# Modulated transformer layer with HGRN and retention heads, then mixture of experts

A Trainium2 kernel in Tile, and a series of changes to it. Each change is traced through the code, then its result is given.

The kernel normalises eight 128-token tiles of `x`, builds the shift and scale from `c` and `w_ada`, runs HGRN and retention heads, and then routes tokens through experts block by block. Large SBUF tiles share the tag `s` with 18 slots, and PSUM is split into the tags `pp` and `pc` with four banks each. Matrix operands are split into a high and a low `float32r` part, and `PASSES` adds three products per pair. In the expert loop `fetch` gathers token rows through `gixs`, `xT_of` transposes them, `moe_gu` multiplies, and `moe_down` scatters with addition into `ax_s`. Semaphores follow from the traced reads and writes, and inside `manual_schedule` the listed engines keep the order of the code.

## The inputs

The reference program's inputs, by name, type and shape:

~~~text
x: float32 [1, 1024, 1024]
c: float32 [1, 1024]
positions: int32 [1, 1024]
w_ada: float32 [1, 1024, 6144]
b_ada: float32 [1, 6144]
w_in: float32 [1, 1024, 4096]
w_out: float32 [1, 1024, 1024]
hgrn_lb: float32 [2, 512]
hgrn_norm_w: float32 [1, 512]
ret_norm_w: float32 [1, 512]
post_ln1_w: float32 [1, 1024]
post_ln1_b: float32 [1, 1024]
w_rg: float32 [1, 1024, 4]
b_rg: float32 [1, 4]
w_re: float32 [1, 1024, 32]
b_re: float32 [1, 32]
w_gate: float32 [1, 32, 1024, 512]
w_up: float32 [1, 32, 1024, 512]
w_down: float32 [1, 32, 512, 1024]
post_ln2_w: float32 [1, 1024]
post_ln2_b: float32 [1, 1024]
~~~

## The kernel

This version passes the check below. Parts that the changes do not touch are left out, as marked.

~~~python
import math
from contextlib import ExitStack
from itertools import zip_longest
import concourse.bass as bass
import concourse.tile as tile
from concourse import mybir
from concourse._compat import with_exitstack
from concourse.masks import make_identity
FT = mybir.dt.float32
FR = mybir.dt.float32r
BF = mybir.dt.bfloat16
I32 = mybir.dt.int32
AF = mybir.ActivationFunctionType
OP = mybir.AluOpType
AX = mybir.AxisListType
LNEXP = "natural_log_exp_and_others"
NSTAT = 3
ROOM = ((1, (128, 128)), (2, (128, 64)), (5, (128,)), (6, (96,)), (7, (64,)), (8, (48,)))
DFIRST, DSTEP = 5, 6
AHEAD = 3
LOADS = ((24, 14), (10 ** 6, 11))
U0 = 9
NPE = 6
# ... lines 24 to 30 left out
):
    nc = tc.nc
    T = x.shape[1]
    D = x.shape[2]
    NT = T // 128
    KT = D // 128
    NE = w_gate.shape[1]
    NG = 4
    EPG = NE // NG
    ALPHA = 2.0 ** 0.25
    EPS = 1e-5
    C = 128
    DK = 128
    lgam = [math.log(1.0 - 2.0 ** (-5.0 - h)) for h in range(4)]
    consts = ctx.enter_context(tc.tile_pool(name="consts", bufs=1))
    dram = ctx.enter_context(tc.tile_pool(name="dram", bufs=1, space=bass.MemoryType.DRAM))
    psum = ctx.enter_context(tc.tile_pool(name="psum", bufs=1, space=bass.MemoryType.PSUM))
    big = ctx.enter_context(tc.tile_pool(name="big", bufs=1))
    def stile(dt, name):
        return big.tile([128, 2048], dt, name=name, tag="s", bufs=18)
    def pp(name="pp"):
        return psum.tile([128, 512], FT, name=name, tag="pp", bufs=4)
    def pc(name="pc"):
        return psum.tile([128, 512], FT, name=name, tag="pc", bufs=4)
    mod_s = dram.tile([4, D], FT, name="mod_s")
    o_s = [dram.tile([T // 2, D], FT, name=f"o_s{i}") for i in range(2)]
    h_s = dram.tile([T, D], FT, name="h_s")
    ax_s = dram.tile([T, D], FT, name="ax_s")
    x2 = x.rearrange("b t d -> (b t) d")
    out2 = out.rearrange("b t d -> (b t) d")
    def bcast_row(ap1d, n):
        return bass.AP(tensor=ap1d.tensor, offset=ap1d.offset, ap=[[0, 128], [1, n]])
    ident = consts.tile([128, 128], FT, name="ident")
    make_identity(nc, ident)
    jp = consts.tile([128, 128], FT, name="jp")
    nc.gpsimd.iota(jp, pattern=[[1, 128]], base=0, channel_multiplier=-1,
                   allow_small_or_imprecise_dtypes=True)
    pcol = consts.tile([128, 1], FT, name="pcol")
    nc.gpsimd.iota(pcol, pattern=[[0, 1]], base=0, channel_multiplier=1,
                   allow_small_or_imprecise_dtypes=True)
    causal = consts.tile([128, 128], FT, name="causal")
    nc.vector.tensor_scalar(causal, jp, 0.0, None, op0=OP.is_ge)
    ones = consts.tile([128, 128], FT, name="ones")
    nc.vector.memset(ones, 1.0)
    eps_c = consts.tile([128, 1], FT, name="eps_c")
    nc.vector.memset(eps_c, EPS)
    xg0 = consts.tile([128, D], FT, name="xg0")
    ogl = xg0.rearrange("p (b c e) -> p b c e", b=2, c=4)
    accx = ctx.enter_context(ExitStack())
    accp = accx.enter_context(tc.tile_pool(name="accp", bufs=1))
    small = accp.tile([32, 128], FT, name="small")
    ccol = accp.tile([128, KT], FT, name="ccol")
    nc.scalar.dma_start(ccol, c.rearrange("b (p k) -> (b p) k", k=KT))
    nc.scalar.dma_start(small[0:8, :], hgrn_lb.rearrange("l (h p) -> (l h) p", p=128))
    nc.scalar.dma_start(small[8:12, :], hgrn_norm_w.rearrange("l (h p) -> (l h) p", p=128))
    nc.scalar.dma_start(small[12:16, :], ret_norm_w.rearrange("l (h p) -> (l h) p", p=128))
    nc.scalar.dma_start(small[16:32, :], b_ada[0, 0:2 * D].rearrange("(j p) -> j p", p=128))
    csig = accp.tile([128, KT], FT, name="csig")
    nc.scalar.preload_act_table_set(LNEXP)
    def c_silu():
        nc.scalar.activation(csig, ccol, AF.Exp, scale=-1.0)
        nc.vector.tensor_scalar(csig, csig, 1.0, None, op0=OP.add)
        nc.vector.reciprocal(csig, csig)
        nc.vector.tensor_mul(csig, csig, ccol)
    cols = consts.tile([128, 32], FT, name="cols")
    ps = pc()
    nc.tensor.transpose(ps[:, :32], small, ident[:32, :32])
    nc.vector.tensor_copy(cols, ps[:, :32])
    nw = cols[:, 8:16]
    lbt = accp.tile([128, 4, 4], FT, name="lbt")
    nc.vector.tensor_max(lbt[:, 0, :], cols[:, 0:4], cols[:, 4:8])
    nc.vector.tensor_sub(lbt[:, 1, :], cols[:, 0:4], lbt[:, 0, :])
    nc.vector.tensor_sub(lbt[:, 2, :], cols[:, 4:8], lbt[:, 0, :])
    nc.scalar.activation(lbt[:, 1:3, :], lbt[:, 1:3, :], AF.Exp)
    nc.vector.tensor_add(lbt[:, 0, :], lbt[:, 1, :], lbt[:, 2, :])
    nc.vector.reciprocal(lbt[:, 3, :], lbt[:, 0, :])
    lb = accp.tile([128, 4], FT, name="lb")
    omlb = accp.tile([128, 4], FT, name="omlb")
    nc.vector.tensor_mul(lb, lbt[:, 1, :], lbt[:, 3, :])
    nc.vector.tensor_scalar(omlb, lb, -1.0, 1.0, op0=OP.mult, op1=OP.add)
    retm = accp.tile([128, 4, 128], FT, name="retm")
    qrow = accp.tile([128, 4, 128], FT, name="qrow")
    kcol = accp.tile([128, 4], FT, name="kcol")
    mcol = accp.tile([128, 4], FT, name="mcol")
    trow = accp.tile([128, 128], FT, name="trow")
    nc.gpsimd.iota(trow, pattern=[[1, 128]], base=1, channel_multiplier=0,
                   allow_small_or_imprecise_dtypes=True)
    lgb = accp.tile([128, 3, 4], FT, name="lgb")
# ... lines 119 to 123 left out
    def ada_acc(j):
        acc = accp.tile([128, D], FT, name="acc", tag="acc", bufs=1)
        nc.gpsimd.memset(acc, 0.0)
        nc.gpsimd.dma_start(acc[0:1, :], b_ada[0:1, j * D:(j + 1) * D])
        for q in range(4):
# ... lines 129 to 131 left out
            for i in range(2):
                nc.vector.scalar_tensor_tensor(acc, wv[:, i, :], csig[:, 2 * q + i:2 * q + i + 1], acc,
                                               op0=OP.mult, op1=OP.add)
        return acc
    def ada_row(j, acc, add):
        row = acc[0:1, :]
        for s in range(2):
            ps = pc()
            nc.tensor.matmul(ps[0:1, :], ones[:, 0:1], acc[:, s * 512:(s + 1) * 512], start=True, stop=True)
            nc.vector.tensor_scalar(row[:, s * 512:(s + 1) * 512], ps[0:1, :], add, None, op0=OP.add)
        nc.gpsimd.dma_start(mod_s[j - 2:j - 1, :], row)
    sh1 = accp.tile([128, KT], FT, name="sh1")
    sc1 = accp.tile([128, KT], FT, name="sc1")
    xin = [stile(FT, f"xin{i}").rearrange("p (n d) -> p n d", n=2) for i in range(NT // 2)]
    def xv(n):
        return xin[n // 2][:, n % 2, :]
    wad = {}
    def ada_load(kp, j):
        w = stile(FT, "wada")
        wad[kp, j] = w.rearrange("p (k e) -> p k e", k=KT)
        nc.sync.dma_start(wad[kp, j], wada_v[:, :, j * D + kp * 256:j * D + (kp + 1) * 256])
    for n in range(NT):
        nc.sync.dma_start(xv(n), x2[n * 128:(n + 1) * 128, :])
    ada_load(0, 1)
    ada_load(0, 0)
    mv = accp.tile([128, NT, 2], FT, name="mv")
    rstd = accp.tile([128, NT], FT, name="rstd")
    nmr = accp.tile([128, NT], FT, name="nmr")
    def ln_stats(st_pool, src, mv_out):
        st = st_pool.tile([128, 2, 6], FT, name="st", tag="st", bufs=3)
        for s in range(2):
            nc.vector.bn_stats(st[:, s, :], src[:, s * 512:(s + 1) * 512])
        nc.vector.bn_aggr(mv_out, st.rearrange("p a b -> p (a b)"))
    def rstd_of(dst, var, scale=1.0):
        nc.scalar.activation(dst, var, AF.Ln, bias=eps_c[:dst.shape[0]], scale=scale)
        nc.scalar.activation(dst, dst, AF.Exp, scale=-0.5)
    def x_stats(n):
        ln_stats(accp, xv(n), mv[:, n, :])
    def x_norm(n):
        s = slice(n, n + 2)
        rstd_of(rstd[:, s], mv[:, s, 1])
        nc.vector.scalar_tensor_tensor(nmr[:, s], mv[:, s, 0], -1.0, rstd[:, s], op0=OP.mult, op1=OP.mult)
        for i in (n, n + 1):
            nc.scalar.activation(xv(i), xv(i), AF.Identity, bias=nmr[:, i:i + 1], scale=rstd[:, i:i + 1])
    win_v = w_in[0].rearrange("(k p) e -> p k e", p=128)
    PASSES = ((0, 0), (0, 1), (1, 0))
    def split(raw, name, eng=nc.vector):
        hi, lo = stile(FR, name + "h"), stile(FR, name + "l")
        nc.scalar.activation(hi, raw, AF.Copy)
        eng.tensor_tensor(lo, raw, hi.bitcast(FT), op=OP.subtract)
        return hi, lo
    later = []
    def granule(col0, col1, eng=nc.vector):
        raw = stile(FT, "wraw")
        rv = raw.rearrange("p (k i e) -> p k i e", k=KT, i=2)
        for i, c0 in enumerate((col0, col1)):
            nc.sync.dma_start(rv[:, :, i, :], win_v[:, :, c0:c0 + 128])
        if eng is None:
            g = stile(FR, "gwh"), stile(FR, "gwl")
            later.append((g, raw))
        else:
            g = split(raw, "gw", eng)
        return [t.rearrange("p (k i e) -> p k i e", k=KT, i=2) for t in g]
# ... lines 195 to 215 left out
    def hX(half, a, kt):
        key = half, a, kt // 4
        if key not in hs_t:
            hs_t[key] = stile(FR, "h%d%d%d" % key).rearrange("p (k t) -> p k t", k=4)
        return hs_t[key][:, kt % 4, :]
    pre = {}
    with tc.tile_pool(name="pA", bufs=1) as pA:
        bcol = cols[:, 16:32]
        acs, aps = {}, {}
        for i in (1, 0):
            for half in range(2):
                pre[i, half] = pp()
        def ada_first(kp, j):
            if kp == 4:
                return
            ac2 = pA.tile([128, 2, 256], FT, name=f"acs{j}", tag=f"acs{j}", bufs=2)
            for i in range(2):
                nc.scalar.activation(ac2[:, i, :], wad[kp, j][:, i, :], AF.Copy, scale=csig[:, i:i + 1])
            acs[kp, j] = ac2
        def ada_sum(kp, j, ks):
# ... lines 236 to 238 left out
            for i in ks:
                nc.vector.scalar_tensor_tensor(ac2[:, i % 2, :], wad[kp, j][:, i, :], csig[:, i:i + 1],
                                               ac2[:, i % 2, :], op0=OP.mult, op1=OP.add)
            if ks[-1] == KT - 1:
                nc.vector.tensor_add(ac2[:, 0, :], ac2[:, 0, :], ac2[:, 1, :])
        def ada_mm(kp, j):
            if kp == 4:
                return
            if j == 1:
                aps[kp] = pc()
            for q in range(2):
                nc.tensor.matmul(aps[kp][:, 2 * j + q:2 * j + q + 1], acs[kp, j][:, 0, q * 128:(q + 1) * 128],
                                 ones[:, 0:1], start=True, stop=True)
        def ada_start(j):
            pr = pA.tile([128, 4, 256], FT, name="pr", tag="pr", bufs=2)
            w = wad[0, j]
            for i in range(4):
                nc.scalar.activation(pr[:, i, :], w[:, i, :], AF.Copy, scale=csig[:, i:i + 1])
            for i in range(4):
                nc.vector.scalar_tensor_tensor(pr[:, i, :], w[:, 4 + i, :], csig[:, 4 + i:5 + i], pr[:, i, :],
                                               op0=OP.mult, op1=OP.add)
            nc.vector.tensor_add(pr[:, 0:2, :], pr[:, 0:2, :], pr[:, 2:4, :])
            if j == 1:
                aps[0] = pc()
            for q in range(2):
                for i in range(2):
                    nc.tensor.matmul(aps[0][:, 2 * j + q:2 * j + q + 1], pr[:, i, q * 128:(q + 1) * 128],
                                     ones[:, 0:1], start=(i == 0), stop=(i == 1))
        def ada_cols(kp):
            if kp == 4:
                return
            k2 = slice(2 * kp, 2 * kp + 2)
            nc.vector.tensor_add(sh1[:, k2], aps[kp][:, 0:2], bcol[:, k2])
            nc.vector.scalar_tensor_tensor(sc1[:, k2], aps[kp][:, 2:4], 1.0, bcol[:, KT + 2 * kp:KT + 2 * kp + 2],
                                           op0=OP.add, op1=OP.add)
        def h_turn(kt, half):
            ps = pc()
            for n in range(4):
                nc.tensor.transpose(ps[:, n * 128:(n + 1) * 128], xv(4 * half + n)[:, kt * 128:(kt + 1) * 128], ident)
            return ps
        def h_tile(kt, half, ps):
            v = pA.tile([128, 512], FT, name="v", tag="v", bufs=3)
            nc.scalar.activation(v, ps, AF.Identity, bias=sh1[:, kt:kt + 1], scale=sc1[:, kt:kt + 1])
            nc.scalar.activation(hX(half, 0, kt), v, AF.Copy)
            nc.vector.tensor_sub(hX(half, 1, kt), v, hX(half, 0, kt).bitcast(FT))
        def h_prod(kt, i):
            for half in range(2):
                for m, (wa, xa) in enumerate(PASSES):
                    nc.tensor.matmul(pre[i, half], g0[wa][:, kt, i, :], hX(half, xa, kt),
                                     start=(kt == 0 and m == 0), stop=(kt == KT - 1 and m == 2))
        with tc.manual_schedule(engines={mybir.EngineType.Activation, mybir.EngineType.DVE,
                                         mybir.EngineType.Pool, mybir.EngineType.PE}):
            for n in range(NT):
                x_stats(n)
                if n == 1:
                    c_silu()
                if n > 1 and n % 2 == 0:
                    x_norm(n - 2)
            g0 = granule(0, 512, None)
            gt0, raw0 = later[0]
            for kp in range(1, 4):
                for j in (1, 0):
                    ada_load(kp, j)
            ada_start(1)
            half_of = [slice(0, 1024), slice(1024, 2048)]
            x_norm(6)
            ps0 = [h_turn(0, half) for half in range(2)]
            ada_start(0)
            nc.scalar.activation(gt0[0][:, half_of[0]], raw0[:, half_of[0]], AF.Copy)
            ada_cols(0)
            for half in range(2):
                h_tile(0, half, ps0[half])
            def g0_low(i):
                nc.vector.tensor_sub(gt0[1][:, half_of[i]], raw0[:, half_of[i]], gt0[0][:, half_of[i]].bitcast(FT))
            g0_low(0)
            ada_first(1, 1)
            ada_sum(1, 1, range(2, KT))
            for kt in range(KT):
                kp, j = kt // 2 + 1, 1 - kt % 2
                sp = (kp, 0) if j else (kp + 1, 1)
                if kp == 4:
                    sp = (4, 0)
                if not j:
                    ada_cols(kp)
                more = kt < KT - 1
                ps = [h_turn(kt + 1, half) for half in range(2)] if more else []
                ada_first(*sp)
                ada_sum(*sp, range(2, 5))
                if more:
                    h_tile(kt + 1, 0, ps[0])
                ada_sum(*sp, range(5, KT))
                if more:
                    h_tile(kt + 1, 1, ps[1])
                if kt == 0:
                    nc.scalar.activation(gt0[0][:, half_of[1]], raw0[:, half_of[1]], AF.Copy)
                if kt == 1:
                    g0_low(1)
# ... lines 336 to 341 left out
    with tc.tile_pool(name="pB", bufs=1) as pB:
        def t512(tag, bufs=1, dt=FT):
            return pB.tile([128, 512], dt, name=tag, tag=tag, bufs=bufs)
        def c4(ap):
            return ap.rearrange("p (c t) -> p c t", c=4)
        cosT = pB.tile([128, T], FT, name="cosT", tag="cosT", bufs=1)
        sinT = pB.tile([128, T], FT, name="sinT", tag="sinT", bufs=1)
        aT = []
        for i in range(2):
            a = pB.tile([128, 4, 128], FT, name=f"aT{i}", tag=f"aT{i}", bufs=1)
            nc.gpsimd.memset(a, 0.0)
            aT.append(a)
        def out_tile(u):
            if u["hh"] == 7:
                return ogl[:, u["half"]]
            return pB.tile([128, 4, 128], FT, name="og", tag="og", bufs=2)
        def store_og(og, half, hh):
            if hh == 7:
                return
            dst = o_s[half][:, hh * 128:(hh + 1) * 128].rearrange("(c p) e -> p c e", p=128)
            nc.gpsimd.dma_start(dst, og)
# ... lines 363 to 368 left out
        def rope_tables():
            fr = accp.tile([1, 128], FT, name="fr", tag="fr", bufs=1)
# ... lines 371 to 374 left out
            frc = accp.tile([128, 1], FT, name="frc")
# ... lines 376 to 378 left out
            sgn = accp.tile([128, 1], FT, name="sgn")
            nc.gpsimd.memset(sgn[0:64, :], 1.0)
            nc.gpsimd.memset(sgn[64:128, :], -1.0)
            TWO_PI = 2.0 * math.pi
            MAGIC = 1.5 * 2.0 ** 23
# ... lines 384 to 395 left out
        def rope_sin(sgn):
            nc.scalar.activation(cosT, sinT, AF.Sin, scale=0.5)
            nc.scalar.activation(sinT, sinT, AF.Sin, scale=sgn)
            nc.vector.tensor_mul(cosT, cosT, cosT)
            nc.vector.tensor_scalar(cosT, cosT, -2.0, 1.0, op0=OP.mult, op1=OP.add)
        def ln_exp_table():
            nc.scalar.preload_act_table_set(LNEXP)
# ... lines 403 to 408 left out
        def hgrn_q(u):
            pq = pre[0, u["half"]] if u["hh"] == 0 else proj_t(u["gqk"], 0, u["half"])
            u["qp"] = t512("qp", 2)
            nc.scalar.activation(u["qp"], pq, AF.Sigmoid)
            nc.vector.tensor_mul(u["qp"], u["qp"], pq)
        def vg_part(u, cp):
            if cp == 0:
                u["v"] = pB.tile([128, 4, 128], FT, name="v", tag="v", bufs=2)
                u["gs"] = pB.tile([128, 4, 128], FT, name="gs", tag="gs", bufs=2)
# ... lines 418 to 422 left out
        def hgrn_exp(u):
# ... lines 424 to 431 left out
            bs = pB.tile([128, 3, 4], FT, name="bs", tag="bs", bufs=2)
# ... lines 433 to 440 left out
            ebl = pB.tile([128, 4], FT, name="ebl", tag="ebl", bufs=2)
# ... lines 442 to 444 left out
            u["bs"], u["ebl"] = bs, ebl
        def k_tok(u, scale):
            ps = pc()
            n = 3 if u["half"] == 1 else 4
# ... lines 449 to 466 left out
        def mix(u):
# ... lines 468 to 476 left out
            for cc in range(4):
                sl = slice(cc * 128, (cc + 1) * 128)
                first = half == 0 and cc == 0
                S = st.get("S")
                if hgrn and not first:
                    U = pB.tile([128, 128], FT, name="U", tag="SU", bufs=7)
# ... lines 483 to 488 left out
                Sn = pB.tile([128, 128], FT, name="S", tag="SU", bufs=7)
                if hgrn:
                    if first:
                        nc.scalar.activation(Sn, pkv[:, sl], AF.Copy, scale=u["ebl"][:, cc:cc + 1])
                    else:
                        kvs = pB.tile([128, 128], FT, name="kvs", tag="kvs", bufs=2)
# ... lines 495 to 512 left out
        def hgrn_sq(u):
            u["og"] = out_tile(u)
            u["ss"] = pB.tile([128, 4], FT, name="ss", tag="ss", bufs=2)
            nc.scalar.activation(u["og"], u["po"], AF.Square)
            nc.vector.tensor_reduce(u["ss"], u["og"], axis=AX.X, op=OP.add)
# ... lines 518 to 545 left out
        def ret_stats(u):
            st6 = pB.tile([128, 4, 6], FT, name="st6", tag="st6", bufs=2)
            u["mv"] = pB.tile([128, 4, 2], FT, name="mv4", tag="mv4", bufs=2)
# ... lines 549 to 551 left out
        def ret_out(u):
            og = out_tile(u)
            rs = pB.tile([128, 4], FT, name="ss", tag="ss", bufs=2)
# ... lines 555 to 561 left out
        def parts(u):
            if u["hh"] < 4:
                return (hgrn_z, hgrn_q, hgrn_exp), (hgrn_scores, mix, hgrn_sq, hgrn_out)
            return ((lambda w: ret_part(w, 1, "kp")), (lambda w: ret_part(w, 0, "qp")), None), \
                   (ret_scores, mix, ret_stats, ret_out)
        grs = {0: [g0, None]}
        def load_head(hh, k):
            base = 0 if hh < 4 else 2048
            c0 = base + 128 * (hh % 4) + (1024 if k else 0)
            grs.setdefault(hh, [None, None])[k] = granule(c0, c0 + 512)
# ... lines 572 to 588 left out
        def oT_tile(i):
            return stile(FR, f"oT{i}").rearrange("p (a k t) -> p a k t", a=2, k=KT)
# ... lines 591 to 604 left out
        with tc.manual_schedule(engines={mybir.EngineType.Activation}):
            for n in range(17):
# ... lines 607 to 647 left out
                if n == 13:
                    g1row = accp.tile([128, D], FT, name="g1row", tag="acc", bufs=1)
# ... lines 650 to 667 left out
    lgp = ctx.enter_context(tc.tile_pool(name="lgp", bufs=1, reuse_waits="tile"))
    NV = NT * NE
    def rpl(name, shape, dt=FT):
        return lgp.tile(shape, dt, name=name)
# ... lines 672 to 677 left out
    ROW = [rpl(f"row{i}", [128, NT, 128], BF) for i in range(2)]
# ... lines 679 to 704 left out
    eid = lgp.tile([1, NE], I32, name="eid")
    class Stream:
        def __init__(self):
            self.seq, self.at, self.raw, self.hl, self.reg = [], {}, [], [], {}
            for b in range(NE + 1):
                for m, p in ((0, b), (1, b), (2, b - 1)):
                    if 0 <= p < NE:
                        self.at[p, m] = len(self.seq)
                        self.seq += [(p, m, 0), (p, m, 1)]
        def load(self, k, dma=nc.sync):
            while len(self.raw) <= min(k, len(self.seq) - 1):
                b, m, i = self.seq[len(self.raw)]
                e = order[b]
                if e >= NSTAT:
                    if b not in self.reg:
                        self.reg[b] = nc.values_load(eid[0:1, e:e + 1], engines=[mybir.EngineType.SP],
                                                     min_val=0, max_val=NE - 1)
                    e = self.reg[b]
                raw = stile(FT, "mraw")
                dma.dma_start(raw, wstat[m][bass.ds(e, 1), :, i, :].rearrange("o p d -> (o p) d"))
                self.raw.append(raw)
        def split(self, k, eng=nc.vector):
            while len(self.hl) <= min(k, len(self.seq) - 1):
                self.load(len(self.hl))
                k1 = len(self.hl)
                pool = self.seq[k1][1:] == (0, 0) and self.seq[k1][0] > 3
                self.hl.append(split(self.raw[k1], "gm", nc.gpsimd if pool else eng))
        def use(self, b, m, i):
            return self.hl[self.at[b, m] + i]
        def done(self, b, m, i):
            k = self.at[b, m] + i
            self.split(k + 1 + AHEAD)
            self.load(k + next(a for last, a in LOADS if k < last))
    stream = Stream()
# ... lines 739 to 741 left out
    M = [rpl(f"M{i}", [128, NT, NG, EPG]) for i in range(2)]
# ... lines 743 to 746 left out
    def gate_parts(r, dst, src):
        nc.vector.tensor_copy(dst[0], src)
        nc.vector.tensor_sub(r, src, dst[0])
        nc.vector.tensor_copy(dst[1], r)
        nc.vector.tensor_sub(r, r, dst[1])
        nc.vector.tensor_copy(dst[2], r)
    def match(Pm, io, v, c0, c1):
        for c in range(c0, c1):
            nc.vector.tensor_scalar(Pm[:, c, :], io[:, :Pm.shape[2]], v[:, c], None, op0=OP.is_equal)
    def slots(dst, Pm, inf, n=0, N=NT):
        for cc in range(NT):
            nc.tensor.matmul(dst, Pm[:, cc, :], inf[:, cc], start=(n + cc == 0), stop=(n + cc == N - 1))
    def tokens_at(gix, hi, lo):
        nc.vector.scalar_tensor_tensor(gix, hi, 4096.0, lo, op0=OP.add, op1=OP.add)
    def gather(gix, xg):
        nc.gpsimd.indirect_dma_start(
            out=xg, out_offset=None, in_=h_s[:, :],
            in_offset=bass.IndirectOffsetOnAxis(ap=gix, axis=0),
            bounds_check=T - 1, oob_is_err=False)
    def table(dst, fact, o0, o1):
        for i in range(2):
            for c in range(NT):
                nc.tensor.matmul(dst, ROW[i][:, c, :], fact[i][:, c, :, o0:o1],
                                 start=(i + c == 0), stop=(i == 1 and c == NT - 1))
    def rank_of(c0, c1, prk):
        cs = slice(c0, c1)
        n = c1 - c0
        tm = [pC.tile([128, n, NE], FT, name=f"tm{i}", tag=("pm", "rem")[i], bufs=1) for i in range(2)]
# ... lines 775 to 782 left out
    def row_of(i, cs):
        n = cs.stop - cs.start
        nc.vector.tensor_tensor(ROW[i][:, cs], iob[:, None, :].to_broadcast([128, n, 128]),
                                rank[i][:, cs].unsqueeze(2).to_broadcast([128, n, 128]), op=OP.is_equal)
    def facts_of(dst, src, m):
        shape = list(dst.shape)
        nc.vector.tensor_tensor(dst, m[:, :, None, :].to_broadcast(shape), src.unsqueeze(3).to_broadcast(shape),
                                op=OP.mult)
    NR = NT - 3
    F0, FS = 25, 1
    SPARE = (36, 40, 44)
    def rtile(name, shape):
        return pC.tile([128] + shape, FT, name="r" + name, tag="r" + name, bufs=1)
    def bc(ap, k):
        return ap.unsqueeze(2).to_broadcast([128, ap.shape[1], k])
# ... lines 798 to 847 left out
    def route_keep(c0, c1, prk):
        nc.vector.tensor_copy(rk[:, c0:c1], prk[0])
        if c0:
            nc.vector.tensor_copy(cnt, prk[1])
    scope = ExitStack()
    with tc.tile_pool(name="pC", bufs=1, reuse_waits="tile") as pC:
        loads = {}
        def c_load(n):
            dma = nc.sync if n < 2 else nc.gpsimd
            ot = None
            if n:
                ot = pC.tile([128, D - 128], FT, name="ot", tag="ot", bufs=2)
                (nc.sync if n < 2 else nc.scalar).dma_start(ot, o_s[n // 4][(n % 4) * 128:(n % 4 + 1) * 128, :D - 128])
            xt = pC.tile([128, D], FT, name="xt", tag="xt", bufs=2)
# ... lines 862 to 872 left out
        lg = pC.tile([128, NT, 36], FT, name="lg")
        wrt = pC.tile([128, KT, 36], FT, name="wrt")
        brt = pC.tile([128, 36], FT, name="brt")
# ... lines 876 to 881 left out
        Mb = pC.tile([128, NT, NE], BF, name="Mb")
        Mbs = pC.tile([128, NE], BF, name="Mbs")
        fact_s = [pC.tile([128, NT, 2, NSTAT], BF, name=f"fact_s{i}") for i in range(2)]
        hl0 = pC.tile([128, 2, NSTAT], FT, name="hl0")
        oT.append(oT_tile(1))
        def c_in(n):
            ot, xt = loads[n]
            if n:
                o_transposed(n, ot)
            return xt
        def c_mm(n, xt, at, fill=(), spare=()):
            bb = n % 2
            t = pC.tile([128, D], FT, name="t", tag="t", bufs=2)
# ... lines 895 to 899 left out
            for s, kt, wa, xa in todo:
# ... lines 901 to 906 left out
                now = sum(cnt_)
                if now in at:
                    at[now]()
                if fill and now >= F0 and (now - F0) % FS == 0:
                    next(fill, None)
                if now in SPARE and spare:
                    spare.pop(0)()
            for _ in fill:
                pass
            return t
        def c_st1(t):
            m1 = pC.tile([128, 2], FT, name="m1", tag="m1", bufs=2)
            r1 = pC.tile([128, 1], FT, name="r1", tag="r1", bufs=2)
            ln_stats(pC, t, m1)
            rstd_of(r1, m1[:, 1:2])
            return m1, r1
        def c_ln1(t, m1, r1):
            nc.vector.scalar_tensor_tensor(t, t, m1[:, 0:1], rows[1], op0=OP.subtract, op1=OP.mult)
            nc.vector.scalar_tensor_tensor(t, t, r1, rows[2], op0=OP.mult, op1=OP.add)
        def c_st2(t):
            m2 = pC.tile([128, 2], FT, name="m2", tag="m2", bufs=2)
            r2 = pC.tile([128, 1], FT, name="r2", tag="r2", bufs=2)
            ln_stats(pC, t, m2)
            rstd_of(r2, m2[:, 1:2])
            return m2, r2
        def h_store(n):
            nc.sync.dma_start(h_s[n * 128:(n + 1) * 128, :], h2t[n])
        h2t = {}
        def c_h2(n, t, m2, r2):
            h2 = pC.tile([128, D], FT, name="h2", tag="h2", bufs=2)
            h2t[n] = h2
            nc.vector.scalar_tensor_tensor(h2, t, m2[:, 0:1], rows[3], op0=OP.subtract, op1=OP.mult)
            if n == NT - 1:
                dr = pC.tile([128, 128], FT, name="dr", tag="dr", bufs=1)
                nc.scalar.activation(dr, ident, AF.Copy, scale=r2)
                ps = [pp(), pp()]
                for s in range(2):
                    sl = slice(s * 512, (s + 1) * 512)
                    nc.tensor.matmul(ps[s], ones[0:1, :], rows[0][0:1, sl], start=True, stop=False)
                    nc.tensor.matmul(ps[s], dr, h2[:, sl], start=False, stop=True)
                for s in range(2):
                    nc.scalar.activation(h2[:, s * 512:(s + 1) * 512], ps[s], AF.Copy)
                return
            nc.vector.scalar_tensor_tensor(h2, h2, r2, rows[0], op0=OP.mult, op1=OP.add)
            if n < NT - 2:
                h_store(n)
        def ax_store(n):
            nc.sync.dma_start(ax_s[n * 128:(n + 1) * 128, :], xts[n])
        def c_ax(n, t):
            nc.scalar.activation(xts[n], t, AF.Copy, scale=ALPHA)
            if n < NT - 2:
                ax_store(n)
        def c_out(t):
            hT2 = pC.tile([128, KT, 128], FT, name="hT2", tag="hT2", bufs=1)
            for s in range(2):
                ps = pc()
                for j in range(4):
                    nc.tensor.transpose(ps[:, j * 128:(j + 1) * 128], t[:, 4 * s + j::KT], ident)
                nc.scalar.activation(hT2[:, 4 * s:4 * s + 4, :].rearrange("p k t -> p (k t)"), ps, AF.Copy)
            return hT2
        def c_logits(hT2):
# ... lines 968 to 973 left out
        def c_lg1(n, pl, m1, r1):
            lg1a(n, pl, m1)
            lg1b(n, r1)
        def lg1a(n, pl, m1):
            nc.vector.scalar_tensor_tensor(lg[:, n, :], wsum[:, 3], m1[:, 0:1], pl[:, :36], op0=OP.mult, op1=OP.subtract)
        def lg1b(n, r1):
            nc.vector.scalar_tensor_tensor(lg[:, n, :], lg[:, n, :], r1, wsum[:, 2], op0=OP.mult, op1=OP.subtract)
        def c_lg2(n, m2, r2):
            lg2a(n, m2)
            lg2b(n, r2)
        def lg2a(n, m2):
            nc.vector.scalar_tensor_tensor(lg[:, n, :], wsum[:, 1], m2[:, 0:1], lg[:, n, :], op0=OP.mult, op1=OP.add)
        def lg2b(n, r2):
            nc.vector.scalar_tensor_tensor(lg[:, n, :], lg[:, n, :], r2, brt, op0=OP.mult, op1=OP.add)
        mcol = pC.tile([128, 4, KT], FT, name="mcol")
        for i, src in enumerate((mod_s[1], mod_s[2], post_ln1_b[0], post_ln1_w[0])):
            nc.sync.dma_start(mcol[:, i, :], src.rearrange("(p k) -> p k", k=KT))
        wsh = pC.tile([128, KT, 36], FT, name="wsh", tag="pm", bufs=1)
        wred = pC.tile([128, 4, 36], FT, name="wred", tag="rem", bufs=1)
        wsum = pC.tile([128, 4, 36], FT, name="wsum")
# ... lines 994 to 998 left out
        def w_sums():
            ps = pc()
            nc.tensor.matmul(ps[:, :144], ones, wred.rearrange("p i e -> p (i e)"), start=True, stop=True)
            nc.vector.tensor_copy(wsum.rearrange("p i e -> p (i e)"), ps[:, :144])
            nc.vector.tensor_add(brt, brt, wsum[:, 0])
# ... lines 1004 to 1013 left out
        def logits(n):
            pl = yield from c_logits(hT[n])
            c_lg1(n, pl, *s1[n])
            c_lg2(n, *s2[n])
        E = mybir.EngineType
# ... lines 1019 to 1025 left out
            def ahead():
                xts[n + 1] = c_in(n + 1)
                if n + 2 < NT:
                    c_load(n + 2)
                if n == 1:
                    w_sums()
# ... lines 1032 to 1088 left out
    pG = ctx.enter_context(tc.tile_pool(name="pG", bufs=1, reuse_waits="tile"))
    g2row = pG.tile([128, D], FT, name="g2row", tag="g2row", bufs=1)
    nc.sync.dma_start(g2row, bcast_row(mod_s[3], D))
    rtx = ctx.enter_context(ExitStack())
    rt = rtx.enter_context(tc.tile_pool(name="rt", bufs=1, reuse_waits="tile"))
    def rtl(name, shape, dt=FT):
        return rt.tile(shape, dt, name=name)
# ... lines 1096 to 1103 left out
    def moe_xT(B):
        n = B["n"]
        xT = pG.tile([128, 2, KT, 128], FR, name="xT", tag="xT", bufs=2)[:, :, :, :n]
        for s in range(2):
            ps = pp()
            for j in range(4):
                nc.tensor.transpose(ps[:, j * n:(j + 1) * n], B["xg"][:, 4 * s + j::KT], ident[:n, :n])
            pv = ps[:, :4 * n].rearrange("p (k t) -> p k t", k=4)
            sl = slice(4 * s, 4 * s + 4)
            nc.scalar.activation(xT[:, 0, sl, :], pv, AF.Copy)
            nc.vector.tensor_sub(xT[:, 1, sl, :], pv, xT[:, 0, sl, :].bitcast(FT))
        B["xT"] = xT
    def moe_gu(Bs, get, between=lambda: None, last=lambda: None):
        def products(m, B):
            ps = pp()[:B["n"]]
            n = 0
            for kt in range(KT):
                if kt % 4 == 0:
                    gv = [t.rearrange("p (k f) -> p k f", k=4) for t in get(m, kt // 4, False)]
                for wa, xa in PASSES:
                    nc.tensor.matmul(ps, B["xT"][:, xa, kt, :], gv[wa][:, kt % 4, :],
                                     start=(n == 0), stop=(n == 3 * KT - 1))
                    n += 1
                if kt == 3 and B is Bs[-1]:
                    get(m, 0, True)
            if m == 0:
                B["ac"] = pG.tile([128, 512], FT, name="ac", tag="ac", bufs=2)[:B["n"]]
                nc.scalar.activation(B["ac"], ps, AF.Silu)
            else:
                if B is Bs[-1]:
                    last()
                nc.vector.tensor_mul(B["ac"], B["ac"], ps)
        for B in Bs:
            products(0, B)
            if B is Bs[0]:
                between()
            if B is Bs[-1]:
                get(0, 1, True)
            products(1, B)
    def moe_aT(B):
# ... lines 1144 to 1146 left out
        aTt = pG.tile([128, 2, 4, 128], FR, name="aTt", tag="aTt", bufs=2)[:, :, :, :n]
# ... lines 1148 to 1151 left out
    def moe_down(Bs, get, ahead=lambda: None):
        for B in Bs:
# ... lines 1154 to 1168 left out
            y = state["pM"].tile([128, D], FT, name="y", tag="y", bufs=2)[:B["n"]]
            for s in range(2):
                sl = slice(s * 512, (s + 1) * 512)
                nc.vector.scalar_tensor_tensor(y[:, sl], py[s], B["gt"], g2row[:B["n"], sl], op0=OP.mult, op1=OP.mult)
            nc.gpsimd.indirect_dma_start(
                out=ax_s[:, :], out_offset=bass.IndirectOffsetOnAxis(ap=B["gix"][:, :1], axis=0),
                in_=y, in_offset=None, bounds_check=T - 1, oob_is_err=False, compute_op=OP.add)
            if B is Bs[-1]:
                get(2, 1, True)
    def slot_info(Pms, infos):
        pi = pc()
        for k, (Pm, inf) in enumerate(zip(Pms, infos)):
            slots(pi[:Pm.shape[2], :5], Pm, inf, k * NT, len(Pms) * NT)
        return pi
    flat = [(b, q) for b in range(NE) for q in range(len(room[order[b]]))]
    blocks = {}
    TWO = sorted(doubles)
    assert TWO == list(range(NSTAT, NSTAT + len(TWO))) and len(TWO) <= 3
    def fetch(t, do=True):
        if t >= len(flat):
            return
        b, q = flat[t]
        o = order[b]
        n = room[o][q]
        col = NE + TWO.index(o) if q else o
        blocks[b, q] = moe_gather(gixs[:n, col:col + 1], gats[:n, col:col + 1], n, do)
    def tiles_of(b):
        return [blocks[b, q] for q in range(len(room[order[b]]))]
    def xT_of(t):
        if t < len(flat):
            moe_xT(blocks[flat[t]])
            if t != 1:
                fetch(t + 2)
    fetch(0, False)
    fetch(1, False)
    og_ = rpl("og_", [128, NE])
    def places():
# ... lines 1206 to 1212 left out
    def order_of():
        nc.vector.tensor_scalar(og_, og_, float(NSTAT), None, op0=OP.add)
        nc.vector.tensor_copy(og_[:, :NSTAT], iot[:, :NSTAT])
        os_ = rtl("os_", [128, NE])
        nc.vector.tensor_mul(os_[:NE], og_[:NE], ident[:NE, :NE])
        oc = rtl("oc", [128, 1])
        nc.vector.tensor_reduce(oc[:NE], os_[:NE], axis=AX.X, op=OP.add)
        nc.vector.tensor_scalar(os_[:NE], iot[:NE, :NE], oc[:NE], None, op0=OP.is_equal)
        return os_
    def order_out(os_):
        pe_ = pc()
        nc.tensor.matmul(pe_[0:1, :NE], pcol[:NE], os_[:NE], start=True, stop=True)
        nc.vector.tensor_copy(eid, pe_[0:1, :NE])
    def route_gates():
        pst = rtl("pst", [128, NT])
        nc.vector.tensor_reduce(pst, gd, axis=AX.X, op=OP.add)
        nc.vector.reciprocal(pst, pst)
        den = rtl("den", [128, NT])
        nc.vector.tensor_scalar(den, ee, 1.0, None, op0=OP.add)
        nc.vector.reciprocal(den, den)
        nc.vector.tensor_mul(gates[0], pst, den)
        nc.vector.tensor_mul(gates[1], gates[0], ee)
# ... lines 1235 to 1240 left out
    fact2 = [pG.tile([128, NT, 5, len(TWO)], BF, name=f"fact2{i}") for i in range(2)]
    NTW = len(TWO)
    def facts(pi, c0, o0, o1):
        w = o1 - o0
        v = [pi[:, k * w:(k + 1) * w] for k in range(5)]
        sc = pG.tile([128, 3, w], FT, name=f"sc{c0}")
# ... lines 1247 to 1251 left out
    def all_facts():
        for i in range(2):
            nc.vector.tensor_mul(tmp[i], Ms[i], og_[:, None, :].to_broadcast([128, NT, NE]))
        for i in range(2):
            nc.vector.tensor_reduce(place[i], tmp[i], axis=AX.X, op=OP.add)
        for i in range(2):
            nc.vector.tensor_tensor(tmp[i], iot[:, None, :NE].to_broadcast([128, NT, NE]),
                                    place[i].unsqueeze(2).to_broadcast([128, NT, NE]), op=OP.is_equal)
        for i in range(2):
            facts_of(fact[i][:, :, 0:2], tok, tmp[i])
        for i in range(2):
            facts_of(fact[i][:, :, 2:5], gparts[:, i], tmp[i])
    def all_slots():
        pi = pc()
        table(pi[:, :5 * NE], fact, 0, NE)
        for i in range(2):
            nc.scalar.activation(fact2[i], fact[i][:, :, :, NSTAT:NSTAT + NTW], AF.Copy)
        facts(pi, 0, 0, NE)
    def more_rows():
        for i in range(2):
            nc.vector.tensor_scalar(rank[i], rank[i], -128.0, None, op0=OP.add)
            row_of(i, slice(0, NT))
    def more_slots():
        pi = pc()
        table(pi[:, :5 * NTW], fact2, 0, NTW)
        facts(pi, NE, 0, NTW)
# ... lines 1278 to 1289 left out
    def rest():
# ... lines 1291 to 1298 left out
        for q in range(1, NT - 1):
            nc.vector.scalar_tensor_tensor(nb, cnt, 128.0 * q, nb, op0=OP.is_gt, op1=OP.add)
        nc.vector.tensor_tensor_scan(oend, ones[:, :NE], nb, 0.0, op0=OP.mult, op1=OP.add)
        nc.vector.tensor_sub(ost, oend, nb)
        nc.vector.scalar_tensor_tensor(ost, ost, 128.0, cov, op0=OP.mult, op1=OP.subtract)
        nc.vector.tensor_copy(nov_i, oend[:, NE - 1:NE])
        nc.vector.memset(jt, 0.0)
    getw = [(lambda m, i, done, b=b: (stream.done if done else stream.use)(b, m, i)) for b in range(NE)]
    at = {f: t for t, f in enumerate(flat)}
    for b in range(NE):
        for B in tiles_of(b - 1) if b > 1 else []:
            moe_aT(B)
        def between():
            if b == 1:
                moe_aT(blocks[0, 0])
                all_facts()
            if (b, 1) in at:
                xT_of(at[b, 1])
        def last():
            if b == 1:
                all_slots()
                fetch(3)
        def ahead():
            if b == 2:
                more_slots()
            if b == 1:
                rtx.close()
                state["pM"] = ctx.enter_context(tc.tile_pool(name="pM", bufs=1, reuse_waits="tile"))
            elif b == NE - 1:
                moe_aT(blocks[b, 0])
        moe_gu(tiles_of(b), getw[b], between, last)
        if b == 2:
            more_rows()
        if b < NE - 1:
            xT_of(at[b + 1, 0])
        if b == 0:
            getw[0](1, 1, True)
            route_gates()
        else:
            if b == NE - 6:
                rest()
# ... lines 1340 to 1352 left out
    with tc.For_i(0, nov, 1):
        codes, infov = [], []
        for i in range(2):
            tv = lr_[i][:, :NV].rearrange("p (c e) -> p c e", c=NT)
            r = pM.tile([128, NT], FT, name="lr", tag="lr", bufs=1)
            cd = pM.tile([128, NT], FT, name=f"cd{i}", tag=f"cd{i}", bufs=1)
# ... lines 1359 to 1366 left out
            iv = pM.tile([128, NT, 5], BF, name=f"iv{i}", tag=f"iv{i}", bufs=1)
            for k in range(2):
                nc.vector.tensor_copy(iv[:, :, k], tok[:, :, k])
            gate_parts(pM.tile([128, NT], FT, name="lgr", tag="lgr", bufs=1),
# ... lines 1371 to 1373 left out
        ej = pM.tile([128, 1], FT, name="ej", tag="ej", bufs=1)
        wix = pM.tile([128, 2], I32, name="wix", tag="wix", bufs=1)
# ... lines 1376 to 1388 left out
        sc = pM.tile([128, 8], FT, name="sc", tag="sc", bufs=1)
        gix = pM.tile([128, 1], I32, name="gix", tag="gix", bufs=1)
        gt = pM.tile([128, 1], FT, name="gt", tag="gt", bufs=1)
# ... lines 1392 to 1395 left out
        B = moe_gather(gix, gt, 128)
# ... lines 1397 to 1414 left out
    with tc.manual_schedule(engines={E.Activation, E.DVE, E.Pool, E.PE}):
        psb = {}
        def bias(n):
            psb[n] = [(pp if n // 2 % 2 else pc)() for _ in range(2)]
            for s in range(2):
                nc.tensor.matmul(psb[n][s], ident, lw[:, 1, s * 512:(s + 1) * 512], start=True, stop=False)
        lns = {}
        def stats(n):
            t = axt[n // 2][:, n % 2, :]
            m1 = pM.tile([128, 2], FT, name="m1", tag="m1", bufs=NT)
            r1 = pM.tile([128, 2], FT, name="r1", tag="r1", bufs=NT)
# ... lines 1426 to 1428 left out
        def norm(n):
            t, m1, r1 = lns[n]
            nc.vector.reciprocal(r1[:, 0:1], r1[:, 0:1])
            if n < NPE:
                nc.gpsimd.tensor_scalar(r1[:, 1:2], m1[:, 0:1], r1[:, 0:1], -1.0, op0=OP.mult, op1=OP.mult)
                nc.scalar.activation(t, t, AF.Identity, bias=r1[:, 1:2], scale=r1[:, 0:1])
        def weigh(n, eng):
            t, m1, r1 = lns[n]
            eng.tensor_tensor(t, t, lw[:, 0, :], op=OP.mult)
            for s in range(2):
                nc.tensor.matmul(psb[n][s], ident, t[:, s * 512:(s + 1) * 512], start=False, stop=True)
        def put(n):
            t = lns[n][0]
            for s in range(2):
                nc.scalar.activation(t[:, s * 512:(s + 1) * 512], psb[n][s], AF.Copy)
            nc.sync.dma_start(out2[n * 128:(n + 1) * 128, :], t)
# ... lines 1445 to 1454 left out
        V, P = nc.vector, nc.gpsimd
# ... lines 1456 to 1462 left out
_INS = ["x", "c", "positions", "w_ada", "b_ada", "w_in", "w_out", "hgrn_lb", "hgrn_norm_w", "ret_norm_w",
        "post_ln1_w", "post_ln1_b", "w_rg", "b_rg", "w_re", "b_re", "w_gate", "w_up", "w_down",
        "post_ln2_w", "post_ln2_b"]
def kernel(**inputs):
# ... lines 1467 to 1473 left out
    for name in _INS:
        a = _np.ascontiguousarray(inputs[name])
        arrays[f"in_{name}_dram"] = a
        args.append(nc.dram_tensor(f"in_{name}_dram", a.shape, _mybir.dt.from_np(a.dtype), kind="ExternalInput").ap())
    args.append(nc.dram_tensor("out_0_dram", inputs["x"].shape, _mybir.dt.float32, kind="ExternalOutput").ap())
# ... lines 1479 to 1483 left out
~~~

## The check

Each version is built for the chip and then run in the instruction-level simulator with its race detector on. The run must end, and the outputs must be finite and agree with the reference within bounds. A version can fail by a data race (a PSUM bank conflict among them), a semaphore race, a deadlock, NaN or inf, wrong values, a read of memory that it has not written, or a refusal by the build. The simulator fills memory that was never written with NaN and refuses most reads of bytes that still belong to an earlier tile. Tile gives a tile its slot at its first write; tiles of one tag take their slots in the order in which the code first writes them, while other ready work may be reordered; a deadlock over slots is found when the kernel is built.

## Change 1, to the kernel above

~~~diff
--- before.py
+++ after.py
@@ -79,19 +79,18 @@
     accx = ctx.enter_context(ExitStack())
     accp = accx.enter_context(tc.tile_pool(name="accp", bufs=1))
     small = accp.tile([32, 128], FT, name="small")
-    ccol = accp.tile([128, KT], FT, name="ccol")
-    nc.scalar.dma_start(ccol, c.rearrange("b (p k) -> (b p) k", k=KT))
     nc.scalar.dma_start(small[0:8, :], hgrn_lb.rearrange("l (h p) -> (l h) p", p=128))
     nc.scalar.dma_start(small[8:12, :], hgrn_norm_w.rearrange("l (h p) -> (l h) p", p=128))
     nc.scalar.dma_start(small[12:16, :], ret_norm_w.rearrange("l (h p) -> (l h) p", p=128))
+    ccol = accp.tile([128, KT], FT, name="ccol")
     nc.scalar.dma_start(small[16:32, :], b_ada[0, 0:2 * D].rearrange("(j p) -> j p", p=128))
+    nc.scalar.dma_start(ccol, c.rearrange("b (p k) -> (b p) k", k=KT))
     csig = accp.tile([128, KT], FT, name="csig")
     nc.scalar.preload_act_table_set(LNEXP)
-    def c_silu():
-        nc.scalar.activation(csig, ccol, AF.Exp, scale=-1.0)
-        nc.vector.tensor_scalar(csig, csig, 1.0, None, op0=OP.add)
-        nc.vector.reciprocal(csig, csig)
-        nc.vector.tensor_mul(csig, csig, ccol)
+    nc.scalar.activation(csig, ccol, AF.Exp, scale=-1.0)
+    nc.vector.tensor_scalar(csig, csig, 1.0, None, op0=OP.add)
+    nc.vector.reciprocal(csig, csig)
+    nc.vector.tensor_mul(csig, csig, ccol)
     cols = consts.tile([128, 32], FT, name="cols")
     ps = pc()
     nc.tensor.transpose(ps[:, :32], small, ident[:32, :32])
@@ -151,9 +150,10 @@
         wad[kp, j] = w.rearrange("p (k e) -> p k e", k=KT)
         nc.sync.dma_start(wad[kp, j], wada_v[:, :, j * D + kp * 256:j * D + (kp + 1) * 256])
     for n in range(NT):
+        if n == 4:
+            ada_load(0, 1)
+            ada_load(0, 0)
         nc.sync.dma_start(xv(n), x2[n * 128:(n + 1) * 128, :])
-    ada_load(0, 1)
-    ada_load(0, 0)
     mv = accp.tile([128, NT, 2], FT, name="mv")
     rstd = accp.tile([128, NT], FT, name="rstd")
     nmr = accp.tile([128, NT], FT, name="nmr")
@@ -250,20 +250,19 @@
                 nc.tensor.matmul(aps[kp][:, 2 * j + q:2 * j + q + 1], acs[kp, j][:, 0, q * 128:(q + 1) * 128],
                                  ones[:, 0:1], start=True, stop=True)
         def ada_start(j):
-            pr = pA.tile([128, 4, 256], FT, name="pr", tag="pr", bufs=2)
+            pr = [pA.tile([128, 256], FT, name=f"pr{i}", tag=f"pr{i}", bufs=1) for i in range(5)]
             w = wad[0, j]
             for i in range(4):
-                nc.scalar.activation(pr[:, i, :], w[:, i, :], AF.Copy, scale=csig[:, i:i + 1])
-            for i in range(4):
-                nc.vector.scalar_tensor_tensor(pr[:, i, :], w[:, 4 + i, :], csig[:, 4 + i:5 + i], pr[:, i, :],
-                                               op0=OP.mult, op1=OP.add)
-            nc.vector.tensor_add(pr[:, 0:2, :], pr[:, 0:2, :], pr[:, 2:4, :])
+                nc.scalar.activation(pr[i], w[:, i, :], AF.Copy, scale=csig[:, i:i + 1])
+            nc.vector.tensor_scalar(pr[4], w[:, 4, :], csig[:, 4:5], None, op0=OP.mult)
+            for i in range(5, KT):
+                nc.vector.scalar_tensor_tensor(pr[4], w[:, i, :], csig[:, i:i + 1], pr[4], op0=OP.mult, op1=OP.add)
             if j == 1:
                 aps[0] = pc()
             for q in range(2):
-                for i in range(2):
-                    nc.tensor.matmul(aps[0][:, 2 * j + q:2 * j + q + 1], pr[:, i, q * 128:(q + 1) * 128],
-                                     ones[:, 0:1], start=(i == 0), stop=(i == 1))
+                for i in range(5):
+                    nc.tensor.matmul(aps[0][:, 2 * j + q:2 * j + q + 1], pr[i][:, q * 128:(q + 1) * 128],
+                                     ones[:, 0:1], start=(i == 0), stop=(i == 4))
         def ada_cols(kp):
             if kp == 4:
                 return
@@ -288,26 +287,28 @@
                                      start=(kt == 0 and m == 0), stop=(kt == KT - 1 and m == 2))
         with tc.manual_schedule(engines={mybir.EngineType.Activation, mybir.EngineType.DVE,
                                          mybir.EngineType.Pool, mybir.EngineType.PE}):
-            for n in range(NT):
+            for n in range(4):
                 x_stats(n)
-                if n == 1:
-                    c_silu()
                 if n > 1 and n % 2 == 0:
                     x_norm(n - 2)
+            x_norm(2)
+            for j in (1, 0):
+                ada_start(j)
             g0 = granule(0, 512, None)
             gt0, raw0 = later[0]
             for kp in range(1, 4):
                 for j in (1, 0):
                     ada_load(kp, j)
-            ada_start(1)
+            for n in range(4, 8):
+                x_stats(n)
+                if n == 6:
+                    x_norm(4)
             half_of = [slice(0, 1024), slice(1024, 2048)]
+            nc.scalar.activation(gt0[0][:, half_of[0]], raw0[:, half_of[0]], AF.Copy)
             x_norm(6)
-            ps0 = [h_turn(0, half) for half in range(2)]
-            ada_start(0)
-            nc.scalar.activation(gt0[0][:, half_of[0]], raw0[:, half_of[0]], AF.Copy)
             ada_cols(0)
             for half in range(2):
-                h_tile(0, half, ps0[half])
+                h_tile(0, half, h_turn(0, half))
             def g0_low(i):
                 nc.vector.tensor_sub(gt0[1][:, half_of[i]], raw0[:, half_of[i]], gt0[0][:, half_of[i]].bitcast(FT))
             g0_low(0)
~~~

The change moves the `ccol` load and the SiLU steps, issues two `wada` loads between `x` loads, splits `pr` into five single-buffered tiles whose matmuls accumulate in PSUM, and reorders statistics and normalisation. Two things are to be checked: whether the second `ada_start` can reuse `pr0` to `pr4` without a cycle in the fixed engine orders, and whether every `xv` tile is normalised exactly once before `h_turn` reads it.

`pr0` to `pr4` have `bufs=1`, so in `ada_start(0)` the Scalar copies into `pr[0]` to `pr[3]` and the Vector `tensor_scalar` into `pr[4]` wait for the ten matmuls (2 `q` times 5 `i`) of `ada_start(1)`. Those matmuls need four Scalar copies and a four-instruction Vector chain, all earlier in the two orders, and `csig` and `wad[0, 1]`, issued before the scheduled region. Every wait points backwards, so no circle forms. The four column groups share one bank. The Trainium skill's PSUM page says that `first_mm` clears bits and not data, and each group of five ends before the next starts, so `ada_cols(0)` finds complete sums.

The first loop calls `x_stats` for 0 to 3 and `x_norm(0)` at `n == 2`; `x_norm(2)` follows. The second loop covers 4 to 7, with `x_norm(4)` at `n == 6`, when `mv` columns 4 and 5 are written, and `x_norm(6)` comes after it. Each call scales `n` and `n + 1`, so eight tiles are scaled once each, all before `h_turn(0, half)`.

Verdict: it passes the check.

Result: the version passed the check.

## Change 2, on top of change 1

~~~diff
--- before.py
+++ after.py
@@ -728,8 +728,7 @@
             while len(self.hl) <= min(k, len(self.seq) - 1):
                 self.load(len(self.hl))
                 k1 = len(self.hl)
-                pool = self.seq[k1][1:] == (0, 0) and self.seq[k1][0] > 3
-                self.hl.append(split(self.raw[k1], "gm", nc.gpsimd if pool else eng))
+                self.hl.append(split(self.raw[k1], "gm", eng))
         def use(self, b, m, i):
             return self.hl[self.at[b, m] + i]
         def done(self, b, m, i):
@@ -937,17 +936,6 @@
             h2 = pC.tile([128, D], FT, name="h2", tag="h2", bufs=2)
             h2t[n] = h2
             nc.vector.scalar_tensor_tensor(h2, t, m2[:, 0:1], rows[3], op0=OP.subtract, op1=OP.mult)
-            if n == NT - 1:
-                dr = pC.tile([128, 128], FT, name="dr", tag="dr", bufs=1)
-                nc.scalar.activation(dr, ident, AF.Copy, scale=r2)
-                ps = [pp(), pp()]
-                for s in range(2):
-                    sl = slice(s * 512, (s + 1) * 512)
-                    nc.tensor.matmul(ps[s], ones[0:1, :], rows[0][0:1, sl], start=True, stop=False)
-                    nc.tensor.matmul(ps[s], dr, h2[:, sl], start=False, stop=True)
-                for s in range(2):
-                    nc.scalar.activation(h2[:, s * 512:(s + 1) * 512], ps[s], AF.Copy)
-                return
             nc.vector.scalar_tensor_tensor(h2, h2, r2, rows[0], op0=OP.mult, op1=OP.add)
             if n < NT - 2:
                 h_store(n)
@@ -1198,7 +1186,7 @@
     def xT_of(t):
         if t < len(flat):
             moe_xT(blocks[flat[t]])
-            if t != 1:
+            if t not in (1, 2):
                 fetch(t + 2)
     fetch(0, False)
     fetch(1, False)
@@ -1315,10 +1303,13 @@
                 all_facts()
             if (b, 1) in at:
                 xT_of(at[b, 1])
+            elif b < NE - 1:
+                xT_of(at[b + 1, 0])
         def last():
             if b == 1:
                 all_slots()
                 fetch(3)
+                fetch(4)
         def ahead():
             if b == 2:
                 more_slots()
@@ -1330,7 +1321,7 @@
         moe_gu(tiles_of(b), getw[b], between, last)
         if b == 2:
             more_rows()
-        if b < NE - 1:
+        if b < NE - 1 and (b, 1) in at:
             xT_of(at[b + 1, 0])
         if b == 0:
             getw[0](1, 1, True)
~~~

The change puts all `gm` splits on the passed engine, drops the last-tile branch of `c_h2`, moves most `xT_of` calls into `between`, and issues `fetch(4)` in `last`. Two things are to be checked: whether each `fetch` reads `gixs` and `gats` columns already written by `all_slots` or `more_slots`, and whether the two `xT` buffers suffice when the next block's `xT` is written before `products(1, B)`.

`all_slots()` runs in `last` at `b == 1` and calls `facts(pi, 0, 0, NE)`; `fetch(3)` and `fetch(4)` are the next two lines. `xT_of(2)` runs before that, in `between` of block 1, but `t not in (1, 2)` keeps it from fetching. `xT_of(3)` fetches index 5 in `between` of block 2, a first tile because `DFIRST` is 5. Index 6 is fetched in `between` of block 3, after iteration 2, to which `ahead` ties `more_slots()` and the columns from `NE` up. Each of these gathers therefore follows the write of its column.

`xT` has `bufs=2`. In `between`, the next block's `xT` takes the slot of the previous block's tile, whose last reader was `products(1, B)` one iteration earlier. The current tile keeps its slot through `products(1, B)`. A block with two tiles builds its second in `between` and the next block's after `moe_gu`, when its first tile's products are issued. In `c_h2` the last tile gets `h2 * r2 + rows[0]`, the value that the matmuls formed.

Verdict: it passes the check.

Result: the version passed the check.

## Change 3, on top of change 1

~~~diff
--- before.py
+++ after.py
@@ -150,10 +150,9 @@
         wad[kp, j] = w.rearrange("p (k e) -> p k e", k=KT)
         nc.sync.dma_start(wad[kp, j], wada_v[:, :, j * D + kp * 256:j * D + (kp + 1) * 256])
     for n in range(NT):
-        if n == 4:
-            ada_load(0, 1)
-            ada_load(0, 0)
         nc.sync.dma_start(xv(n), x2[n * 128:(n + 1) * 128, :])
+    ada_load(0, 1)
+    ada_load(0, 0)
     mv = accp.tile([128, NT, 2], FT, name="mv")
     rstd = accp.tile([128, NT], FT, name="rstd")
     nmr = accp.tile([128, NT], FT, name="nmr")
~~~

The change issues the two `ada_load` calls for `kp` 0 after all eight `x` loads instead of after the first four. Two things are to be checked: whether the new first-write order of the `xin` and `wada` tiles under tag `s` leaves every tile a slot, and whether `ada_start`, placed before the later `x_stats` calls in the fixed engine orders, can wait for its `wada` tiles without a cycle.

The `xin` and `wada` tiles come from `stile`, tag `s`, with 18 slots. The eight `x` loads first write `xin0` to `xin3`, two halves each, and the two `ada_load` calls then first write the `wada` tiles for (0, 1) and (0, 0). That makes six slots, taken before `granule(0, 512, None)` adds `wraw` and the loop over `kp` adds six more `wada` tiles, thirteen in all. No load into these thirteen tiles has to wait for a release.

`ada_start(1)` stands in the Scalar and Vector orders before `x_stats(4)`. Its first Scalar copy waits for the DMA into `wad[0, 1]` and for `csig`, which was written before the scheduled region. That DMA is issued by `nc.sync`, which is not among the engines of `manual_schedule`, and it fills a free slot from `wada_v`. It waits for no Scalar or Vector instruction, so `x_stats(4)` to `x_stats(7)` are merely delayed behind it. The second `ada_start` waits on `pr0` to `pr4` only for the ten earlier matmuls. No circle exists.

Verdict: it passes the check.

Result: the version passed the check.

## Change 4, to the kernel above

~~~diff
--- before.py
+++ after.py
@@ -1314,6 +1314,8 @@
                 all_facts()
             if (b, 1) in at:
                 xT_of(at[b, 1])
+            elif b < NE - 1:
+                xT_of(at[b + 1, 0])
         def last():
             if b == 1:
                 all_slots()
~~~

The change calls `xT_of(at[b + 1, 0])` inside `between` for blocks without a second tile, and keeps the call after `moe_gu`. Two things are to be checked: whether every `fetch` that `xT_of` now issues earlier reads `gixs` and `gats` columns already written by `all_slots`, and whether calling `xT_of` twice for one block leaves its gathered `xg`, its `xT` and the later `blocks` entries valid.

`xT_of(t)` calls `fetch(t + 2)` for every `t` except 1. The `NE` columns of slot data come from `facts(pi, 0, 0, NE)` in `all_slots`, which `last` calls at `b == 1`; the kernel holds `fetch(3)` until the line after it. `moe_gu` calls `between` after `products(0, B)`, but `last` only inside `products(1, B)`.

At `b == 0` the added call is `xT_of(1)`, which fetches nothing. At `b == 1` the order is `products(0, B)`, `moe_aT(blocks[0, 0])`, `all_facts()`, then the added `xT_of(at[2, 0])`, that is `xT_of(2)`. It issues `fetch(4)`, and only afterwards does `products(1, B)` reach `all_slots()`. Dependencies bind a read to writes traced before it, so this gather reads its `gixs` column with no write in front, in bytes that an earlier tile left.

The repeated `xT_of(2)` after `moe_gu` rebinds `blocks[flat[4]]`, so the early rows are never multiplied. On a chip they would be dropped, but the check refuses the read itself.

Verdict: it reads memory that it has not written, or goes out of bounds.

Result: the version read memory that it had not written, or went out of bounds.

~~~text
RuntimeError: Attempt to read data for sbuf tensor gixs_4631 (id: 481) accessed memory that's potentially conflicting with
  - mv_151 (line 157, id: 34)
~~~

## Change 5, to the kernel above

~~~diff
--- before.py
+++ after.py
@@ -727,8 +727,7 @@
             while len(self.hl) <= min(k, len(self.seq) - 1):
                 self.load(len(self.hl))
                 k1 = len(self.hl)
-                pool = self.seq[k1][1:] == (0, 0) and self.seq[k1][0] > 3
-                self.hl.append(split(self.raw[k1], "gm", nc.gpsimd if pool else eng))
+                self.hl.append(split(self.raw[k1], "gm", eng))
         def use(self, b, m, i):
             return self.hl[self.at[b, m] + i]
         def done(self, b, m, i):
~~~

The change makes `Stream.split` compute every low part on the engine passed in, where some gate halves previously used `nc.gpsimd`. Two things are to be checked: whether the added subtractions fit the Vector engine's issue order without a cycle over the `s` slots, and whether each `gm` low tile is fully written from `raw` and the high part before the matmuls in `products` read it.

In `seq` the half `(p, 0, 0)` has index 6p − 2, so the affected halves start at 22. `done` for half k is traced after the matmuls of half k and asks for splits up to `k + 1 + AHEAD`, which is k + 4. Before `done` for k = 18, the high and low tiles of 18 to 21 hold 8 slots and the raw tiles 22 to 31 hold 10, which is all 18. The matmuls of half 18 free two slots for the pair of 22, and its subtraction frees one for raw 32. From k = 24 the load distance is 11, and from k = 27 on 15 slots suffice. The Vector subtraction thus waits for matmuls traced earlier, whose own pair was subtracted four halves before. No Vector instruction waits for a later one.

`split` writes `lo` with one `tensor_tensor` over the whole 2048-column tile. It reads `raw`, filled by the load, and `hi`, filled by one Scalar copy. `products` reads the same tile as `gv[1]`, so its matmuls wait for the Vector write as they would for a Pool write.

Verdict: it passes the check.

Result: the version passed the check.

## Change 6, on top of change 2

~~~diff
--- before.py
+++ after.py
@@ -1186,7 +1186,7 @@
     def xT_of(t):
         if t < len(flat):
             moe_xT(blocks[flat[t]])
-            if t not in (1, 2):
+            if t != 1:
                 fetch(t + 2)
     fetch(0, False)
     fetch(1, False)
~~~

The change lets `xT_of` issue `fetch(t + 2)` for `t` equal to 2 again, while `last` still issues `fetch(3)` and `fetch(4)`. Two things are to be checked: whether the `gixs` and `gats` columns for `flat` index 4 are written before `xT_of(2)` in `between` gathers with them, and whether fetching one block twice leaves the `xg` slots and the `blocks` entries consistent.

`all_slots()` is called only in `last`, at `b == 1`, and its `facts(pi, 0, 0, NE)` supplies the `NE` columns of slot data. `moe_gu` runs `between` after `products(0, B)` and `last` inside `products(1, B)`. The first blocks have one tile each, so `between` of block 1 takes the `elif` and calls `xT_of(at[2, 0])`, that is `xT_of(2)`. With the guard `t != 1`, this call goes on to `fetch(4)`.

The order in block 1 is therefore `all_facts()`, `moe_xT(blocks[flat[2]])`, the gather for index 4, and later `all_slots()`, `fetch(3)` and `fetch(4)`. The first gather takes its offsets from a `gixs` column that nothing has written yet. A later write cannot order an earlier read, so it finds bytes left by an earlier tile, and the check refuses it.

The second `fetch(4)` rebinds the entry in `blocks`, so `xT_of(4)` reads only the later gather. A chip would therefore throw the early rows away unused, and the refused read is what breaks the version.

Verdict: it reads memory that it has not written, or goes out of bounds.

Result: the version read memory that it had not written, or went out of bounds.

~~~text
RuntimeError: Attempt to read data for sbuf tensor gixs_4649 (id: 489) accessed memory that's potentially conflicting with
  - mv_155 (line 157, id: 34)
~~~

## Change 7, to the kernel above

~~~diff
--- before.py
+++ after.py
@@ -936,17 +936,6 @@
             h2 = pC.tile([128, D], FT, name="h2", tag="h2", bufs=2)
             h2t[n] = h2
             nc.vector.scalar_tensor_tensor(h2, t, m2[:, 0:1], rows[3], op0=OP.subtract, op1=OP.mult)
-            if n == NT - 1:
-                dr = pC.tile([128, 128], FT, name="dr", tag="dr", bufs=1)
-                nc.scalar.activation(dr, ident, AF.Copy, scale=r2)
-                ps = [pp(), pp()]
-                for s in range(2):
-                    sl = slice(s * 512, (s + 1) * 512)
-                    nc.tensor.matmul(ps[s], ones[0:1, :], rows[0][0:1, sl], start=True, stop=False)
-                    nc.tensor.matmul(ps[s], dr, h2[:, sl], start=False, stop=True)
-                for s in range(2):
-                    nc.scalar.activation(h2[:, s * 512:(s + 1) * 512], ps[s], AF.Copy)
-                return
             nc.vector.scalar_tensor_tensor(h2, h2, r2, rows[0], op0=OP.mult, op1=OP.add)
             if n < NT - 2:
                 h_store(n)
~~~

The change removes the last-tile branch of `c_h2`, so that tile's scaling and addition use the Vector instruction that serves the other tiles, instead of matmuls and Scalar copies. Two things are to be checked: whether `rows[0]` holds the same row on all 128 partitions when the last tile reads it, and whether the readers of the last `h2` tile, including its later store, are ordered after the new write.

The remaining line `nc.vector.scalar_tensor_tensor(h2, h2, r2, rows[0], op0=OP.mult, op1=OP.add)` served tiles 0 to 6 and read `rows[0]` on all 128 partitions, one token per partition. Those seven calls need the same per-channel row on every partition, and `c_h2` writes none of `rows`. The removed matmul spread `rows[0][0:1, sl]` over the partitions through `ones[0:1, :]`, and `dr` scaled each row of `h2` by `r2`. Both forms give `h2 * r2 + rows[0]`.

`h2` has `bufs=2`. Tile 7 takes the slot of tile 5, whose `h_store` was issued inside `c_h2`, while tile 6 keeps the other slot. The two Vector instructions on tile 7 are a write and an in-place update, ordered by a generated semaphore, and `r2` comes from `c_st2`, called earlier. `h_store` reads `h2t[n]`, bound to this tile, so a store traced after `c_h2` waits for the second instruction. Dropping `dr` and two `pp` banks only removes waits.

Verdict: it passes the check.

Result: the version passed the check.

## Change 8, on top of change 2

~~~diff
--- before.py
+++ after.py
@@ -728,7 +728,8 @@
             while len(self.hl) <= min(k, len(self.seq) - 1):
                 self.load(len(self.hl))
                 k1 = len(self.hl)
-                self.hl.append(split(self.raw[k1], "gm", eng))
+                pool = self.seq[k1][1:] == (0, 0) and self.seq[k1][0] > 3
+                self.hl.append(split(self.raw[k1], "gm", nc.gpsimd if pool else eng))
         def use(self, b, m, i):
             return self.hl[self.at[b, m] + i]
         def done(self, b, m, i):
~~~

The change has `Stream.split` compute the low part of the first gate half on `nc.gpsimd` for blocks after the fourth, and elsewhere on the engine passed in. Two things are to be checked: whether the subtraction on `nc.gpsimd` takes only SBUF operands and completes before `products` reads the `gm` low tile, and whether its place among the Pool gathers and scatters leaves no cycle over the `s` slots.

`split` hands the engine `lo`, `raw` and `hi`, and all of them come from `stile`, so from the SBUF pool `big`. The Trainium skill's PSUM page bars GpSimd from PSUM, and no operand lies there. One `tensor_tensor` writes all 2048 columns of `lo` after the load of `raw` and the Scalar copy into `hi`. `products` reads that tile as `gv[1]`, so its matmuls wait for the completed Pool instruction.

The half `(p, 0, 0)` has index 6p − 2 and is split by `done` of index 6p − 6, which is `(p - 1, 1, 0)`. That call sits in `products(1, B)` of block p − 1 at `kt == 3`, behind the gather issued in `between`. The gather needs index columns finished by iteration 2. The subtraction needs slots freed by the matmuls of half 6p − 6, traced just before; for p = 4 and 5, four pairs and ten raw tiles make 18 of 18, and later there are fewer. Scatters that follow on Pool wait for `y`, but nothing in front of a scatter waits for that scatter or a later one. All waits point backwards, so no circle closes.

Verdict: it passes the check.

Result: the version passed the check.

## Change 9, on top of change 1

~~~diff
--- before.py
+++ after.py
@@ -299,16 +299,15 @@
             for kp in range(1, 4):
                 for j in (1, 0):
                     ada_load(kp, j)
-            for n in range(4, 8):
-                x_stats(n)
-                if n == 6:
-                    x_norm(4)
+            ada_start(1)
             half_of = [slice(0, 1024), slice(1024, 2048)]
+            x_norm(6)
+            ps0 = [h_turn(0, half) for half in range(2)]
+            ada_start(0)
             nc.scalar.activation(gt0[0][:, half_of[0]], raw0[:, half_of[0]], AF.Copy)
-            x_norm(6)
             ada_cols(0)
             for half in range(2):
-                h_tile(0, half, h_turn(0, half))
+                h_tile(0, half, ps0[half])
             def g0_low(i):
                 nc.vector.tensor_sub(gt0[1][:, half_of[i]], raw0[:, half_of[i]], gt0[0][:, half_of[i]].bitcast(FT))
             g0_low(0)
~~~

The change replaces the loop over `x_stats(4)` to `x_stats(7)` with `x_norm(4)` by further `ada_start(1)` and `ada_start(0)` calls, and takes the first `h_turn` pair before `ada_cols(0)`. Two things are to be checked: whether every `mv` column that `x_norm` reads has been written, and whether the repeated `ada_start` calls leave `aps[0]` with complete sums and its PSUM slots free of a cycle.

`x_stats(n)` is what writes `mv[:, n, :]`. After the diff its only calls stand in `for n in range(4)`, so columns 0 to 3 of the eight are written. `x_norm(6)` remains. It sets `s = slice(n, n + 2)` and calls `rstd_of(rstd[:, s], mv[:, s, 1])`, whose first instruction is the Scalar `Ln` over `mv[:, 6:8, 1]`. No instruction writes those columns, so the read meets memory that was never written and is refused.

`x_norm(4)` is also gone, which leaves `xv(4)` and `xv(5)` unnormalised. That fault would only give wrong values from loaded data.

The repeated `ada_start(1)` binds a fresh `aps[0]` and fills columns 2 and 3; the repeated `ada_start(0)` fills 0 and 1 of the same bank. The first bank has no later reader, so the new one and the two `ps0` banks take three of four `pc` slots. The sums are complete and no circle forms there; the missing statistics decide.

Verdict: it reads memory that it has not written, or goes out of bounds.

Result: the version read memory that it had not written, or went out of bounds.

~~~text
RuntimeError: Attempt to read data for sbuf tensor mv_155 (id: 34) accessed memory that's uninitialized
~~~
